# A change to a kernel

A Trainium2 kernel in raw Bass. Each change is traced through the code before it is run; then its result is given, and at the end why.

## The inputs

From the reference program:

~~~python
D_MODEL = 1024
BATCH = 1
SEQ = 512
DEPTH = 2
HEAD_DIM = 128
RET_HEADS = 4
MOBA_HEADS = 4
FOX_HEADS = 8
RET_WIDTH = RET_HEADS * HEAD_DIM
MOBA_WIDTH = MOBA_HEADS * HEAD_DIM
FOX_WIDTH = FOX_HEADS * HEAD_DIM
RET_CHUNK = 128
MOBA_BLOCK = 256
MOBA_TOPK = 3
MOBA_Q_CHUNK = 32
FOX_Q_BLOCK = 128
N_REL_BUCKETS = 32
REL_MAX_DISTANCE = 128
ROPE_BASE = 10000.0
RMS_EPS = 1e-6
GN_EPS = 1e-5
NEG = -1e30
FFN_HIDDEN = ((8 * D_MODEL + 3 * 256 - 1) // (3 * 256)) * 256
N_EVEN = (DEPTH + 1) // 2
N_ODD = DEPTH // 2
EVEN_IN = 4 * RET_WIDTH + 3 * MOBA_WIDTH
ODD_IN = 3 * FOX_WIDTH + FOX_HEADS
kernel_name = "hybrid_retention_moba_fox_block"
_drawn_inputs = setup_inputs
def setup_inputs(seed: int = 0) -> dict:
    key = jax.random.key(seed)
    ks = jax.random.split(key, 15)
    f32 = jnp.float32
    def w(k, shape, fan_in):
        return jax.random.normal(k, shape, f32) * (fan_in ** -0.5)
    def gain(k, shape):
        return 1.0 + 0.05 * jax.random.normal(k, shape, f32)
    return {
        "x": jax.random.normal(ks[0], (BATCH, SEQ, D_MODEL), f32),
        "rel_bias": 0.5 * jax.random.normal(ks[1], (N_REL_BUCKETS, MOBA_HEADS), f32),
        "norm_mix_pre": gain(ks[2], (DEPTH, D_MODEL)),
        "norm_mix_post": gain(ks[3], (DEPTH, D_MODEL)),
        "norm_ffn_pre": gain(ks[4], (DEPTH, D_MODEL)),
        "norm_ffn_post": gain(ks[5], (DEPTH, D_MODEL)),
        "even_w_in": w(ks[6], (N_EVEN, D_MODEL, EVEN_IN), D_MODEL),
        "even_gn": gain(ks[7], (N_EVEN, RET_WIDTH)),
        "even_w_out": w(ks[8], (N_EVEN, RET_WIDTH + MOBA_WIDTH, D_MODEL), RET_WIDTH + MOBA_WIDTH),
        "odd_w_in": w(ks[9], (N_ODD, D_MODEL, ODD_IN), D_MODEL),
        "odd_b_forget": 2.0 + 0.5 * jax.random.normal(ks[10], (N_ODD, FOX_HEADS), f32),
        "odd_w_out": w(ks[11], (N_ODD, FOX_WIDTH, D_MODEL), FOX_WIDTH),
        "ffn_w_in": w(ks[12], (DEPTH, D_MODEL, 2 * FFN_HIDDEN), D_MODEL),
        "ffn_w_out": w(ks[13], (DEPTH, FFN_HIDDEN, D_MODEL), FFN_HIDDEN),
    }
def setup_inputs(seed=0):
    import zlib
    import numpy as np
    out = dict(_drawn_inputs(seed))
    spreads = {}
    factors = {}
    for name, (base, spread) in spreads.items():
        noise = np.random.default_rng([zlib.crc32(name.encode()), seed]).standard_normal(out[name].shape)
        drawn = base * np.exp(spread * noise) if base else spread * noise
        out[name] = __import__('jax').numpy.asarray(drawn.astype(out[name].dtype))
    for name, factor in factors.items():
        out[name] = (out[name] * factor).astype(out[name].dtype)
    return out
~~~

## The kernel

This version passes the check below. Parts that the changes do not touch are left out, as marked.

~~~python
from contextlib import ExitStack
import numpy as np
import concourse.bass as bass
from concourse import mybir
F32 = mybir.dt.float32
F32R = mybir.dt.float32r
BF16 = mybir.dt.bfloat16
ALU = mybir.AluOpType
ACT = mybir.ActivationFunctionType
AX_X = mybir.AxisListType.X
P = 128
SEQ, DIM, HEAD = 512, 1024, 128
TILES = SEQ // P
KT = DIM // P
RET, MOBA, FOX = 4, 4, 8
HIDDEN = 2816
FT = HIDDEN // P
BUCKETS = 32
MOBA_BLOCK, MOBA_TOPK = 256, 3
assert SEQ // MOBA_BLOCK <= MOBA_TOPK
NEG = -1e30
RMS_EPS, GN_EPS = 1e-6, 1e-5
SCALE = HEAD ** -0.5
DIFFS = SEQ + P
QUERY_ORDER = (3, 0, 2, 1)
RING = 8
AHEAD = 4
CHUNK = 1024
# ... lines 29 to 35 left out
QK1 = FOUT0 + FT
GATE1 = QK1 + 2 * FOX
V1 = GATE1 + 1
OUT1 = V1 + 8
FIN1 = OUT1 + 8
FOUT1 = FIN1 + 2 * FT
N_CHUNKS = FOUT1 + FT
AFTER = [QK0, FIN0, QK1, FIN1, N_CHUNKS]
def build(nc, x_in, weights, norms, gn_gain, rel_bias, forget_bias, ident_in, mask_in, decay_in,
          rotary_in, onehot_in, select_in, out):
    x_tiles = x_in.rearrange("(t p) d -> t p d", p=P)
    out_tiles = out.rearrange("(t p) d -> t p d", p=P)
    bias_rows = nc.dram_tensor("bias_rows", [MOBA, P, DIFFS], F32, kind="Internal")
    with ExitStack() as ctx:
        def sb(name, shape, dt=F32):
            return ctx.enter_context(nc.sbuf_tensor(name, shape, dt))
        def sem(name):
            return ctx.enter_context(nc.semaphore(name))
        arena_at = (nc.sbuf_base + 31) // 32 * 32 + 32
        sb("arena", [P, 90 * 256 + 8])
        def arena(name, shape, kib, dt=F32):
            return nc.alloc_sbuf_tensor_at(name, shape, dt, offset=arena_at + kib * 1024)
        ret_qk = arena("ret_qk", [P, 2 * RET, SEQ], 0)
# ... lines 59 to 62 left out
        decay = arena("decay", [P, RET, SEQ], 56)
        rel = arena("rel", [P, MOBA, SEQ], 64)
        gn = arena("gn", [P, RET * HEAD], 72)
        probs_t = arena("probs_t", [P, 2, TILES, SEQ], 74)
        rotary = arena("rotary", [P, 2, SEQ], 74)
        turned = arena("turned", [P, SEQ], 78)
        onehot = arena("onehot", [P, DIFFS], 80)
        bias_row = arena("bias_row", [P, DIFFS], 83)
        rel_table = arena("rel_table", [P, MOBA], 86)
        fox_qk = arena("fox_qk", [P, 2 * FOX, SEQ], 0)
        fox_v = arena("fox_v", [P, TILES, FOX * HEAD], 32)
        minus_f = arena("minus_f", [P, FOX, SEQ], 48)
        select = arena("select", [P, FOX * P], 64)
        select_r = arena("select_r", [P, FOX * P], 68, F32R)
        f_hi = arena("f_hi", [P, SEQ], 72, F32R)
        f_lo = arena("f_lo", [P, SEQ], 74, F32R)
        gate_work = arena("gate_work", [P, 5, SEQ], 78)
        prod_hi = arena("prod_hi", [P, FT, SEQ], 0, F32R)
        prod_lo = arena("prod_lo", [P, FT, SEQ], 44, F32R)
        x = sb("x", [P, TILES, DIM])
        h_hi = sb("h_hi", [P, KT, SEQ], F32R)
        h_lo = sb("h_lo", [P, KT, SEQ], F32R)
        raw_at = (nc.sbuf_base + 31) // 32 * 32
        w_raw = sb("w_raw", [P, RING, CHUNK])
        w_lo = nc.alloc_sbuf_tensor_at("w_lo", [P, RING, CHUNK], F32R, offset=raw_at)
# ... lines 88 to 94 left out
        ident = sb("ident", [P, P])
# ... lines 96 to 101 left out
        minus_max, row_sum, row_rec = (sb(n, [P, units]) for n in ("minus_max", "row_sum", "row_rec"))
        forget_b = sb("forget_b", [P, 1])
        ps = ctx.enter_context(nc.psum_tensor("ps", [P, 8, SEQ], F32))
        raw_landed = [sem(f"raw_landed{i}") for i in range(RING)]
        hi_done, lo_done, chunk_used = sem("hi_done"), sem("lo_done"), sem("chunk_used")
        x_landed = [sem(f"x_landed{t}") for t in range(TILES)]
        ident_landed, tables_landed = sem("ident_landed"), sem("tables_landed")
        rel_in_landed, rotary_landed = sem("rel_in_landed"), sem("rotary_landed")
        gain_pre_landed, gain_post_landed = sem("gain_pre_landed"), sem("gain_post_landed")
        select_landed, select_ready = sem("select_landed"), sem("select_ready")
        y_done, post_summed, post_rstd, x_updated = (
            sem(n) for n in ("y_done", "post_summed", "post_rstd", "x_updated"))
        pre_summed, pre_rstd, normed, h_turned, h_hi_done, h_ready = (
            sem(n) for n in ("pre_summed", "pre_rstd", "normed", "h_turned", "h_hi_done", "h_ready"))
        evacuated, turned_parts = sem("evacuated"), sem("turned_parts")
        gate_done, gate_scaled = sem("gate_done"), sem("gate_scaled")
        moba_v_done, moba_v_read = sem("moba_v_done"), sem("moba_v_read")
        v_done, fox_v_read = sem("v_done"), sem("fox_v_read")
        rel_rows_done, rel_copied, rel_stored, rel_landed = (
            sem(n) for n in ("rel_rows_done", "rel_copied", "rel_stored", "rel_landed"))
        forget_logit, forget_log, f_ready, f_spread = (
            sem(n) for n in ("forget_logit", "forget_log", "f_ready", "f_spread"))
        ret_scored, ret_decayed, ret_out, ret_centred, ret_summed, ret_rstd, ret_normed, ret_y = (
            sem(n) for n in ("ret_scored", "ret_decayed", "ret_out", "ret_centred", "ret_summed",
                             "ret_rstd", "ret_normed", "ret_y"))
        scored, logits, exped, probs, probs_turned, probs_t_ready = (
            sem(n) for n in ("scored", "logits", "exped", "probs", "probs_turned", "probs_t_ready"))
        head_done, head_hi, head_ready = sem("head_done"), sem("head_hi"), sem("head_ready")
        silu_done, product_done, product_hi, product_ready = (
            sem(n) for n in ("silu_done", "product_done", "product_hi", "product_ready"))
        vec_step, act_step, pool_step = sem("vec_step"), sem("act_step"), sem("pool_step")
        last_summed = sem("last_summed")
        stored = sem("stored")
        block = ctx.enter_context(nc.Block())
        def cols(t, n=1):
            return slice(t * P, (t + n) * P)
        @block.sync
        def _(sp):
            sp.dma_start(x[:, 0], x_tiles[0]).then_inc(x_landed[0], 16)
            sp.dma_start(x[:, 1], x_tiles[1]).then_inc(x_landed[1], 16)
            sp.dma_start(onehot[0:BUCKETS + 1, :], onehot_in).then_inc(rel_in_landed, 16)
            sp.dma_start(rel_table[0:BUCKETS + 1, :], rel_bias).then_inc(rel_in_landed, 16)
            sp.dma_start(w_raw[:, 0], weights[0]).then_inc(raw_landed[0], 16)
# ... lines 145 to 148 left out
            sp.dma_start(w_raw[:, 3], weights[3]).then_inc(raw_landed[3], 16)
            sp.dma_start(rotary[:], rotary_in).then_inc(rotary_landed, 16)
            for i in range(AHEAD, RING):
                sp.dma_start(w_raw[:, i], weights[i]).then_inc(raw_landed[i], 16)
# ... lines 153 to 166 left out
        def _(pool):
            steps = [0]
            def low(c, group=0):
                pool.wait_ge(hi_done, group * RING + (c + 1))
                nc.gpsimd.tensor_tensor(w_lo[:, c % RING], w_raw[:, c % RING],
                                        w_hi[:, c % RING].bitcast(F32), ALU.subtract).then_inc(lo_done, 1)
            def lows(c0, c1):
                n = (c1 - c0) // RING
# ... lines 175 to 179 left out
                for c in range(c0, c1):
                    low(c)
            def own(ins):
                steps[0] += 1
                ins.then_inc(pool_step, 1)
                pool.wait_ge(pool_step, steps[0])
            def rstd(to, of, size, eps, done):
                own(nc.gpsimd.tensor_scalar(of, of, 1.0 / size, eps, ALU.mult, ALU.add))
                nc.gpsimd.tensor_tensor(to, of, minus_half[:, 0:of.shape[1]], ALU.pow).then_inc(done, 1)
            def post_rstds(b, t):
                q = 4 * (b - 1) + t
                if b:
                    pool.wait_ge(post_summed, q + 1)
                    rstd(rstd_post[:, q:q + 1], sum_post[:, q:q + 1], DIM, RMS_EPS, post_rstd)
            def pre_rstds(b, t):
                q = 4 * b + t
                if b < 4:
                    pool.wait_ge(pre_summed, q + 1)
                    rstd(rstd_pre[:, q:q + 1], sum_pre[:, q:q + 1], DIM, RMS_EPS, pre_rstd)
            def boundary(b):
                for t in range(2):
                    post_rstds(b, t)
                    pre_rstds(b, t)
                post_rstds(b, 2)
                if b == 0:
                    low(0)
                    low(1)
                pre_rstds(b, 2)
                post_rstds(b, 3)
                if b == 0:
                    low(2)
                pre_rstds(b, 3)
                if b == 0:
                    low(3)
# ... lines 214 to 248 left out
        def _(act):
            steps = [0]
            def own(ins):
                steps[0] += 1
                ins.then_inc(act_step, 1)
                act.wait_ge(act_step, steps[0])
            def high(c, group=0):
                act.wait_ge(raw_landed[c % RING], group * 16 + 16 * (c // RING + 1))
                nc.scalar.activation(w_hi[:, c % RING], w_raw[:, c % RING], ACT.Copy).then_inc(hi_done, 1)
            def highs(c0, c1):
                n = (c1 - c0) // RING
                if n > 1:
                    with nc.scalar.Fori(0, n) as g:
                        for i in range(RING):
                            high(c0 + i, g)
                    c0 += n * RING
                for c in range(c0, c1):
                    high(c)
# ... lines 267 to 291 left out
            def turned_high(b, t):
                act.wait_ge(h_turned, 4 * b + t + 1)
                nc.scalar.activation(h_hi[:, :, cols(t)],
                                     ps[:, 2 * t:2 * t + 2, :].rearrange("p a (k s) -> p (a k) s", s=P),
                                     ACT.Copy).then_inc(h_hi_done, 1)
            def boundary(b):
                def sums(t, post, pre):
                    if post and b:
                        sum_post_squares(b, t)
                    if pre and b < 4:
                        sum_pre_squares(b, t)
                sums(0, True, True)
                sums(1, True, True)
                sums(2, True, False)
                if b == 0:
                    high(0)
                if b < 4:
                    turned_high(b, 0)
                    turned_high(b, 1)
                if b == 0:
                    high(1)
                    high(2)
                sums(2, False, True)
                if b == 0:
                    high(3)
                sums(3, True, True)
                if b < 4:
                    turned_high(b, 2)
                    turned_high(b, 3)
                if 0 < b < 3:
                    act.wait_ge(normed, 4 * b + 4)
                    act.dma_start(gain_pre[:], norms[b + 1, 0].partition_broadcast(P)).then_inc(gain_pre_landed, 16)
                if 0 < b < 4:
                    act.wait_ge(x_updated, 4 * b)
                    act.dma_start(gain_post[:], norms[b, 1].partition_broadcast(P)).then_inc(gain_post_landed, 16)
            def head_high(hd):
                act.wait_ge(head_done, hd + 1)
                nc.scalar.activation(h_hi[:, hd % KT, :], ps[:, 5 + 2 * (hd % 2), :], ACT.Copy).then_inc(head_hi, 1)
            def attention(heads, unit0, head0, also={}):
                n_units = TILES * heads
                for n in range(n_units + 7):
                    if n < n_units:
                        u, i = unit0 + n, QUERY_ORDER[n % TILES]
                        act.wait_ge(logits, u + 1)
                        nc.scalar.activation(work[:, n % 4, 0:(i + 1) * P], work[:, n % 4, 0:(i + 1) * P],
                                             ACT.Exp, bias=minus_max[:, u:u + 1], scale=-1.0,
                                             accum_out=row_sum[:, u:u + 1]).then_inc(exped, 1)
                    m = n - 3
                    if 0 <= m < n_units:
                        h, i, u = m // TILES, QUERY_ORDER[m % TILES], unit0 + m
                        act.wait_ge(probs_turned, u + 1)
                        if h >= 2:
                            act.wait_ge(head_done, head0 + h - 1)
                        elif unit0 == 0:
                            act.wait_ge(ret_out, RET - 1 + h)
                        nc.scalar.activation(probs_t[:, h % 2, 0:i + 1, cols(i)],
                                             ps[:, 4 + 2 * (u % 2), 0:(i + 1) * P].rearrange("p (j q) -> p j q", q=P),
                                             ACT.Copy).then_inc(probs_t_ready, 1)
                    m = n - 6
                    if m >= 0 and m % TILES == 3:
                        head_high(head0 + m // TILES)
                    if n in also:
                        also[n]()
            def ffn(c0, tile0):
                def pair(p, gate_bank, group=0, step=0):
                    at = group * step
                    c = c0 + 2 * p
                    high(c + AHEAD + 2, group)
                    high(c + AHEAD + 3, group)
                    act.wait_ge(chunk_used, group * RING + (c + 2))
                    if tile0 + p >= 2:
                        act.wait_ge(product_done, at + (tile0 + p - 1))
                    nc.scalar.activation(work[:, p % 2, :], ps[:, gate_bank, :], ACT.Silu).then_inc(silu_done, 1)
                    act.wait_ge(product_done, at + (tile0 + p + 1))
                    nc.scalar.activation(prod_hi[:, at + p, :] if step else prod_hi[:, p, :],
                                         work[:, 2 + p % 2, :], ACT.Copy).then_inc(product_hi, 1)
                high(c0 + AHEAD)
                high(c0 + AHEAD + 1)
                pair(0, 0)
                pair(1, 2)
                with nc.scalar.Fori(0, (FT - 2) // 4) as g:
                    for p in range(2, 6):
                        pair(p, 1 + 4 * (p % 2), g, 4)
            act.dma_start(ident[:], ident_in).then_inc(ident_landed, 16)
            act.dma_start(gain_pre[:], norms[0, 0].partition_broadcast(P)).then_inc(gain_pre_landed, 16)
            boundary(0)
            act.dma_start(decay[:], decay_in).then_inc(tables_landed, 16)
            act.dma_start(gn[:], gn_gain.partition_broadcast(P)).then_inc(tables_landed, 16)
            act.dma_start(masks[:], mask_in).then_inc(tables_landed, 16)
            act.dma_start(forget_b[0:FOX, :], forget_bias).then_inc(tables_landed, 16)
            highs(QK0 + AHEAD, QK0 + 12)
            act.wait_ge(rel_copied, 1)
            act.dma_start(bias_rows.ap(), bias_row[0:MOBA, :].unsqueeze(1).to_broadcast([MOBA, P, DIFFS])).then_inc(rel_stored, 16)
            highs(QK0 + 12, RV0 + 4)
            act.wait_ge(rel_stored, 16)
# ... lines 387 to 391 left out
            def squares_of(h):
                act.wait_ge(ret_centred, h + 1)
                for t in range(TILES):
                    n = TILES * h + t
                    if n:
                        act.wait_ge(ret_summed, n)
                    nc.scalar.activation(squares[:, 0:P], ret_y_rows[:, h, cols(t)], ACT.Square,
                                         accum_out=gn_sum[:, n:n + 1]).then_inc(ret_summed, 1)
            def copy_moba_v(t):
                if t < TILES - 1:
                    act.wait_ge(moba_v_done, t + 1)
                else:
                    act.wait_ge(chunk_used, OUT0)
                nc.scalar.activation(moba_v[:, t, :], ps[:, 5 + 2 * (t % 2), :], ACT.Copy).then_inc(moba_v_read, 1)
# ... lines 406 to 410 left out
            def last_squares():
                squares_of(3)
                copy_moba_v(3)
            def load_gains():
                act.wait_ge(head_done, RET)
                act.dma_start(gain_post[:], norms[0, 1].partition_broadcast(P)).then_inc(gain_post_landed, 16)
                act.dma_start(gain_pre[:], norms[1, 0].partition_broadcast(P)).then_inc(gain_pre_landed, 16)
            attention(MOBA, 0, RET, {
                1: lambda: copy_moba_v(2), 2: last_squares, 4: lambda: head_high(0),
                5: lambda: head_high(1), 7: lambda: head_high(2), 8: lambda: head_high(3),
                9: lambda: high(OUT0 + 3), 14: load_gains})
            highs(OUT0 + 4, FIN0 + AHEAD)
            boundary(1)
            ffn(FIN0, 0)
            highs(FOUT0 + AHEAD + 2, QK1 + AHEAD)
            boundary(2)
            act.dma_start(select[0:FOX, :], select_in).then_inc(select_landed, 16)
            highs(QK1 + AHEAD, GATE1 + 7)
            act.wait_ge(forget_logit, 1)
            own(nc.scalar.activation(gate_work[0:FOX, 3, :], gate_work[0:FOX, 2, :], ACT.Exp))
            nc.scalar.activation(gate_work[0:FOX, 2, :], gate_work[0:FOX, 3, :], ACT.Ln, bias=1.0).then_inc(forget_log, 1)
            highs(GATE1 + 7, OUT1 + 6)
            def copy_v(*tiles):
                for t in tiles:
                    if t < TILES - 1:
                        act.wait_ge(v_done, t + 1)
                    else:
                        act.wait_ge(chunk_used, OUT1)
                    nc.scalar.activation(fox_v[:, t, SEQ:2 * SEQ], ps[:, 4 + t, :], ACT.Copy).then_inc(fox_v_read, 1)
            attention(FOX, TILES * MOBA, KT, {2: lambda: copy_v(0, 2), 3: lambda: copy_v(1, 3)})
            highs(OUT1 + 6, FIN1 + AHEAD)
# ... lines 442 to 459 left out
        def _(vec):
            steps = [0]
            def own(ins):
                steps[0] += 1
                ins.then_inc(vec_step, 1)
                vec.wait_ge(vec_step, steps[0])
            def post(b, t):
# ... lines 467 to 474 left out
                own(nc.vector.scalar_tensor_tensor(
                    out=row, in0=ps[:, 2 * t:2 * t + 2, :].rearrange("p a s -> p (a s)"),
                    scalar=rstd_post[:, q:q + 1], in1=gain_post[:], op0=ALU.mult, op1=ALU.mult))
                nc.vector.tensor_tensor(x[:, t], x[:, t], row, ALU.add).then_inc(x_updated, 1)
            def pre(b, t):
                q = 4 * b + t
# ... lines 481 to 487 left out
                nc.vector.scalar_tensor_tensor(
                    out=row, in0=x[:, t], scalar=rstd_pre[:, q:q + 1], in1=gain_pre[:],
                    op0=ALU.mult, op1=ALU.mult).then_inc(normed, 1)
            def turned_low(b, t):
                vec.wait_ge(h_hi_done, 4 * b + t + 1)
                nc.vector.tensor_tensor(
                    h_lo[:, :, cols(t)], ps[:, 2 * t:2 * t + 2, :].rearrange("p a (k s) -> p (a k) s", s=P),
                    h_hi[:, :, cols(t)].bitcast(F32), ALU.subtract).then_inc(h_ready, 1)
            def boundary(b):
                if b in (2, 4):
                    vec.wait_ge(product_ready, FT * b // 2)
                if b:
                    post(b, 0)
                if b < 4:
                    pre(b, 0)
                if b:
                    post(b, 1)
                if b < 4:
                    pre(b, 1)
                    turned_low(b, 0)
                if b:
                    post(b, 2)
                if b < 4:
                    turned_low(b, 1)
                if b == 0:
                    vec.wait_ge(rel_rows_done, 2)
                    nc.vector.tensor_copy(bias_row[0:MOBA, :].rearrange("h (a s) -> h a s", a=2),
                                          ps[0:MOBA, 6:8, 0:DIFFS // 2]).then_inc(rel_copied, 1)
                if b < 4:
                    pre(b, 2)
                if b:
                    post(b, 3)
                if b < 4:
                    pre(b, 3)
                    turned_low(b, 2)
                    turned_low(b, 3)
            def evacuate(to, bank, scale=None):
                if scale is None:
                    ins = nc.vector.tensor_copy(to, ps[:, bank, :])
                else:
                    ins = nc.vector.tensor_scalar(to, ps[:, bank, :], scale, None, ALU.mult)
                ins.then_inc(evacuated, 1)
            def head_low(hd):
                vec.wait_ge(head_hi, hd + 1)
                nc.vector.tensor_tensor(h_lo[:, hd % KT, :], ps[:, 5 + 2 * (hd % 2), :],
                                        h_hi[:, hd % KT, :].bitcast(F32), ALU.subtract).then_inc(head_ready, 1)
            def attention(heads, unit0, head0, table, also={}):
                n_units = TILES * heads
                for n in range(n_units + 8):
                    if n < n_units:
                        u, h, i = unit0 + n, n // TILES, QUERY_ORDER[n % TILES]
                        vec.wait_ge(scored, u + 1)
                        if n >= 4:
                            vec.wait_ge(probs_turned, u - 3)
                        nc.vector.tensor_tensor_reduce(
                            work[:, n % 4, 0:(i + 1) * P], ps[:, u % 4, 0:(i + 1) * P], table(h, i),
                            -1.0, float(np.finfo(np.float32).max), ALU.add, ALU.min,
                            minus_max[:, u:u + 1]).then_inc(logits, 1)
                    m = n - 1
                    if 0 <= m < n_units:
                        u, i = unit0 + m, QUERY_ORDER[m % TILES]
                        vec.wait_ge(exped, u + 1)
                        own(nc.vector.reciprocal(row_rec[:, u:u + 1], row_sum[:, u:u + 1]))
                        nc.vector.tensor_scalar(work[:, m % 4, 0:(i + 1) * P], work[:, m % 4, 0:(i + 1) * P],
                                                row_rec[:, u:u + 1], None, ALU.mult).then_inc(probs, 1)
                    m = n - 7
                    if m >= 0 and m % TILES == 3:
                        head_low(head0 + m // TILES)
                    if n in also:
                        also[n]()
            def ffn(c0, tile0):
                def pair(p, up_bank, group=0, step=0):
                    at = group * step
                    vec.wait_ge(silu_done, at + (tile0 + p + 1))
                    if tile0 + p >= 2:
                        vec.wait_ge(product_ready, at + (tile0 + p - 1))
                    nc.vector.tensor_tensor(work[:, 2 + p % 2, :], work[:, p % 2, :], ps[:, up_bank, :],
                                            ALU.mult).then_inc(product_done, 1)
                    vec.wait_ge(product_hi, at + (tile0 + p + 1))
                    tile = at + p if step else p
                    nc.vector.tensor_tensor(prod_lo[:, tile, :], work[:, 2 + p % 2, :],
                                            prod_hi[:, tile, :].bitcast(F32), ALU.subtract).then_inc(product_ready, 1)
                pair(0, 1)
                pair(1, 3)
                with nc.vector.Fori(0, (FT - 2) // 2) as g:
                    pair(2, 3, g, 2)
                    pair(3, 7, g, 2)
            boundary(0)
            vec.wait_ge(rotary_landed, 16)
            for i in range(2 * RET):
                vec.wait_ge(chunk_used, QK0 + i + 1)
                to, bank = ret_qk[:, i, :], ps[:, i % 4, :]
                nc.vector.tensor_tensor(to, bank, rotary[:, 0, :], ALU.mult).then_inc(turned_parts, 1)
                if i:
                    vec.wait_ge(evacuated, i)
                nc.vector.tensor_tensor(turned[0:64, :], ps[64:128, i % 4, :], rotary[64:128, 1, :],
                                        ALU.mult).then_inc(turned_parts, 1)
                nc.vector.tensor_tensor(turned[64:128, :], ps[0:64, i % 4, :], rotary[0:64, 1, :],
                                        ALU.mult).then_inc(turned_parts, 1)
                vec.wait_ge(turned_parts, 3 * (i + 1))
                nc.vector.tensor_tensor(to, to, turned[:], ALU.add).then_inc(evacuated, 1)
            for i in range(2 * MOBA):
                vec.wait_ge(chunk_used, QK0 + 2 * RET + i + 1)
# ... lines 591 to 596 left out
            def decays(h):
                for j in range(TILES):
                    vec.wait_ge(ret_scored, 4 * h + j + 1)
                    if h >= 2:
                        vec.wait_ge(ret_out, h - 1)
                    nc.vector.tensor_tensor(probs_t[:, h % 2, j, 0:SEQ - j * P], ps[:, j, 0:SEQ - j * P],
                                            decay[:, h, 0:SEQ - j * P], ALU.mult).then_inc(ret_decayed, 1)
            def by_tile(row):
                return row.rearrange("p (t d) -> p t d", d=HEAD)
            def centre(h):
                bank, mean = by_tile(ps[:, 4 + 2 * (h % 2), :]), gn_mean[:, 4 * h:4 * h + 4]
                vec.wait_ge(ret_out, h + 1)
                own(nc.vector.tensor_reduce(mean, bank, AX_X, ALU.add))
                own(nc.vector.tensor_scalar(mean, mean, 1.0 / HEAD, None, ALU.mult))
                nc.vector.tensor_tensor(by_tile(ret_y_rows[:, h, :]), bank, mean.unsqueeze(2).to_broadcast([P, TILES, HEAD]),
                                        ALU.subtract).then_inc(ret_centred, 1)
            def norm(h):
                y = by_tile(ret_y_rows[:, h, :])
                vec.wait_ge(ret_rstd, h + 1)
                vec.wait_ge(ret_centred, h + 1)
                nc.vector.tensor_tensor(
                    y, y, gn_rstd[:, 4 * h:4 * h + 4].unsqueeze(2).to_broadcast([P, TILES, HEAD]),
                    ALU.mult).then_inc(ret_normed, 1)
            for h in range(RET):
                decays(h)
# ... lines 622 to 628 left out
            boundary(1)
            ffn(FIN0, 0)
            boundary(2)
            first = 2 * (RET + MOBA) + TILES
            for scale, g0 in ((SCALE, 0), (None, FOX // 4)):
                with nc.vector.Fori(g0, g0 + FOX // 4) as g:
                    for i in range(4):
                        vec.wait_ge(chunk_used, g * 4 + (QK1 + i + 1))
                        evacuate(fox_qk[:, g * 4 + i, :], i, scale)
            vec.wait_ge(select_landed, 16)
            nc.vector.tensor_copy(select_r[0:FOX, :], select[0:FOX, :]).then_inc(select_ready, 1)
            z, low, neg, one, total = (gate_work[0:FOX, n, :] for n in range(5))
            vec.wait_ge(chunk_used, GATE1 + 1)
            own(nc.vector.tensor_scalar(z, ps[0:FOX, 4, :], forget_b[0:FOX, :], None, ALU.add))
            own(nc.vector.tensor_copy(low, ps[32:32 + FOX, 4, :]))
            own(nc.vector.tensor_tensor(z, z, low, ALU.add))
            own(nc.vector.tensor_scalar(low, z, 0.0, None, ALU.min))
            nc.vector.scalar_tensor_tensor(out=neg, in0=low, scalar=2.0, in1=z, op0=ALU.mult,
                                           op1=ALU.subtract).then_inc(forget_logit, 1)
            vec.wait_ge(forget_log, 1)
            own(nc.vector.tensor_tensor(z, low, neg, ALU.subtract))
            own(nc.vector.memset(one, 1.0))
            own(nc.vector.tensor_tensor_scan(total, one, z, 0.0, ALU.mult, ALU.add))
            own(nc.vector.tensor_copy(f_hi[0:FOX, :], total))
            nc.vector.tensor_tensor(f_lo[0:FOX, :], total, f_hi[0:FOX, :].bitcast(F32), ALU.subtract).then_inc(f_ready, 1)
            vec.wait_ge(chunk_used, V1 + 4)
            for t in range(TILES):
                evacuate(fox_v[:, t, 0:SEQ], t)
            for h in range(FOX):
                vec.wait_ge(f_spread, h + 1)
                evacuate(minus_f[:, h, :], h % TILES)
            attention(FOX, TILES * MOBA, KT, lambda h, i: minus_f[:, h, 0:(i + 1) * P])
            boundary(3)
            ffn(FIN1, FT)
            vec.wait_ge(product_ready, 2 * FT)
            for t in range(TILES - 1):
                post(4, t)
            vec.wait_ge(x_updated, 14)
            for half in range(2):
                at = slice(half * SEQ, (half + 1) * SEQ)
# ... lines 669 to 671 left out
            for half in range(2):
                at = slice(half * SEQ, (half + 1) * SEQ)
                nc.vector.scalar_tensor_tensor(
                    out=x[:, TILES - 1, at], in0=work[:, 2 + half, :], scalar=rstd_post[:, 15:16],
                    in1=x[:, TILES - 1, at], op0=ALU.mult, op1=ALU.add).then_inc(x_updated, 1)
        @block.tensor
        def _(pe):
            mm = nc.tensor.matmul
            def exact(to, held, moved, start, stop):
                mm(to, held[0], moved[0], start=start, stop=False)
                mm(to, held[0], moved[1], start=False, stop=False)
                return mm(to, held[1], moved[0], start=False, stop=stop)
            def column_chunk(c, bank, at=slice(0, SEQ)):
                for k in range(KT):
                    last = exact(ps[:, bank, at], [w[:, c % RING, cols(k)] for w in (w_hi, w_lo)],
                                 [h[:, k, at] for h in (h_hi, h_lo)], k == 0, k == KT - 1)
                return last
            def row_chunk(c, k0, n_k, banks, tiles=range(TILES), source=(h_hi, h_lo), done=None):
                for kk in range(2):
                    k = k0 + kk
                    for t in tiles:
                        last = exact(ps[:, banks[t], :], [s[:, k, cols(t)] for s in source],
                                     [w[:, c % RING, kk * SEQ:(kk + 1) * SEQ] for w in (w_hi, w_lo)],
                                     k == 0, k == n_k - 1)
                        if done is not None and k == n_k - 1 and t < TILES - 1:
                            last.then_inc(done, 1)
                return last
# ... lines 699 to 706 left out
            def first_columns(b):
# ... lines 708 to 716 left out
                for i in range(AHEAD):
                    column_chunk(c0 + i, i, slice(SEQ // 2, SEQ)).then_inc(chunk_used, 1)
            def rows(c0, n, n_k, banks, source=(h_hi, h_lo), ready=None, k0=0):
                for i in range(n):
                    if ready is not None:
                        ready(k0 + 2 * i + 1)
                    pe.wait_ge(lo_done, c0 + i + 1)
                    row_chunk(c0 + i, k0 + 2 * i, n_k, banks, source=source).then_inc(chunk_used, 1)
            def last_rows(b, k0, n_k, banks, source=(h_hi, h_lo)):
                c0 = AFTER[b] - 4
                for t in range(TILES):
# ... lines 728 to 738 left out
            def filler(heads, unit0, c0):
                def tile(t):
                    if t == 0:
                        pe.wait_ge(logits, unit0 + TILES * heads)
                        pe.wait_ge(lo_done, c0 + 1)
                    row_chunk(c0, 0, KT, halves[0], (t,))
                last = TILES * heads
                return {last + 1: lambda: tile(0), last + 2: lambda: tile(1)}
            def project_out(b, c0, head0):
                def ready(k):
                    pe.wait_ge(head_ready, head0 + k + 1)
                row_chunk(c0, 0, KT, halves[0], (2, 3)).then_inc(chunk_used, 1)
                rows(c0 + 1, 3, KT, halves[0], ready=ready, k0=2)
                last_rows(b, 0, KT, halves[1])
            def ffn(b, c_in, c_out, tile0):
                first_columns(b)
                with nc.tensor.Fori(0, (2 * FT - AHEAD) // RING) as g:
                    for i in range(RING):
                        p = (AHEAD + i) // 2
                        pe.wait_ge(product_done, g * 4 + (tile0 + p - 1 + i % 2))
                        pe.wait_ge(lo_done, g * RING + (c_in + AHEAD + i + 1))
                        column_chunk((c_in + AHEAD + i) % RING, 2 * (i % 4) + 1).then_inc(chunk_used, 1)
                def ready(k):
                    pe.wait_ge(product_ready, tile0 + k + 1)
                source = (prod_hi, prod_lo)
                rows(c_out, FT // 2, FT, halves[0], source, ready)
                rows(c_out + FT // 2, FT // 2 - 4, FT, halves[1], source)
                last_rows(b + 1, FT - 8, FT, halves[1], source)
            def attention(heads, unit0, head0, q, k, v, masked, also={}, part=None):
                n_units = TILES * heads
                for n in range(n_units + 6 if part != 0 else TILES):
                    if n < n_units and (n >= TILES or part != 1):
                        u, h, i = unit0 + n, n // TILES, QUERY_ORDER[n % TILES]
                        if n >= 4:
                            pe.wait_ge(logits, u - 3)
                        elif masked:
                            pe.wait_ge(evacuated, first + 2 * FOX + TILES + TILES + n + 1)
                        else:
                            pe.wait_ge(ret_decayed, 4 * (RET - 1) + n + 1)
                        last = mm(ps[:, u % 4, 0:(i + 1) * P], q[:, h, cols(i)], k[:, h, 0:(i + 1) * P],
                                  start=True, stop=True)
                        if masked:
                            last = mm(ps[:, u % 4, cols(i)], masks[:, 0:P], masks[:, P:2 * P],
                                      start=False, stop=True, skip_group_check=True)
                        last.then_inc(scored, 1)
                    if part == 0:
                        continue
                    m = n - 3
                    if 0 <= m < n_units:
                        u, i = unit0 + m, QUERY_ORDER[m % TILES]
                        pe.wait_ge(probs, u + 1)
                        if u >= 2:
                            pe.wait_ge(probs_t_ready, u - 1)
                            if masked and m < 2:
                                pe.wait_ge(fox_v_read, m + 1)
                        else:
                            pe.wait_ge(ret_centred, RET - 1 + u)
                        for j in range(i + 1):
                            last = nc.tensor.transpose(ps[:, 4 + 2 * (u % 2), cols(j)],
                                                       work[:, m % 4, cols(j)], ident[:])
                        last.then_inc(probs_turned, 1)
                    m = n - 5
                    if m >= 0 and m % TILES == 3:
                        h, hd = m // TILES, head0 + m // TILES
                        pe.wait_ge(probs_t_ready, unit0 + m + 1)
                        if hd >= 2:
                            pe.wait_ge(head_ready, hd - 1)
                        if hd == KT:
                            pe.wait_ge(fox_v_read, TILES)
                        for j in range(TILES):
                            last = mm(ps[:, 5 + 2 * (hd % 2), j * P:SEQ], v[:, j, h * HEAD:(h + 1) * HEAD],
                                      probs_t[:, h % 2, j, j * P:SEQ], start=j == 0, stop=j == TILES - 1)
                        last.then_inc(head_done, 1)
                    if n in also:
                        also[n]()
            pe.wait_ge(ident_landed, 16)
            def warm(n):
                for _ in range(n):
                    mm(ps[:, 7, 0:P], ident[:], ident[:], start=True, stop=True)
# ... lines 818 to 822 left out
            for half in range(2):
                mm(ps[0:MOBA, 6 + half, 0:DIFFS // 2], rel_table[0:BUCKETS + 1, :],
                   onehot[0:BUCKETS + 1, half * (DIFFS // 2):(half + 1) * (DIFFS // 2)],
                   start=True, stop=True).then_inc(rel_rows_done, 1)
            first_columns(0)
            for c in range(QK0 + AHEAD, RV0):
                pe.wait_ge(evacuated, c - QK0 - 3)
                pe.wait_ge(lo_done, c + 1)
                column_chunk(c, (c - QK0) % 4).then_inc(chunk_used, 1)
            rows(RV0, 4, KT, [4, 5, 6, 7])
            pe.wait_ge(evacuated, RV0)
            rows(RG0, 4, KT, [0, 1, 2, 3])
            pe.wait_ge(evacuated, RV0 + TILES)
# ... lines 836 to 846 left out
            def ret_scores(h):
                for j in range(TILES):
                    if h >= 1:
                        pe.wait_ge(ret_decayed, 4 * (h - 1) + j + 1)
                    else:
                        pe.wait_ge(gate_done, j + 1)
                    mm(ps[:, j, 0:SEQ - j * P], ret_qk[:, RET + h, cols(j)], ret_qk[:, h, j * P:SEQ],
                       start=True, stop=True).then_inc(ret_scored, 1)
            def ret_output(h):
                pe.wait_ge(ret_decayed, 4 * h + 4)
# ... lines 857 to 881 left out
            def last_output():
                moba_values(2)
                ret_output(3)
# ... lines 885 to 892 left out
            for c in range(QK1 + AHEAD, GATE1):
                pe.wait_ge(evacuated, first + c - QK1 - 3)
                pe.wait_ge(lo_done, c + 1)
                column_chunk(c, (c - QK1) % 4).then_inc(chunk_used, 1)
            pe.wait_ge(lo_done, GATE1 + 1)
            for k in range(KT):
                mm(ps[:, 4, :], w_hi[:, GATE1 % RING, cols(k)], h_hi[:, k, :], start=k == 0, stop=False)
                last = mm(ps[:, 4, :], w_hi[:, GATE1 % RING, cols(k)], h_lo[:, k, :], start=False, stop=k == KT - 1)
            last.then_inc(chunk_used, 1)
            pe.wait_ge(evacuated, first + 2 * FOX)
            rows(V1, 4, KT, [0, 1, 2, 3])
            pe.wait_ge(f_ready, 1)
            pe.wait_ge(select_ready, 1)
            def spread(h):
                pe.wait_ge(evacuated, first + 2 * FOX + h + 1)
                mm(ps[:, h % TILES, :], select_r[0:FOX, cols(h)], f_hi[0:FOX, :], start=True, stop=False)
                mm(ps[:, h % TILES, :], select_r[0:FOX, cols(h)], f_lo[0:FOX, :],
                   start=False, stop=True).then_inc(f_spread, 1)
            def fox(part):
                attention(FOX, TILES * MOBA, KT, fox_qk[:, 0:FOX], fox_qk[:, FOX:2 * FOX], fox_v, True,
                          filler(FOX, TILES * MOBA, OUT1), part)
            for i in range(3):
                rows(V1 + 4 + i, 1, KT, [4, 5, 6, 7], k0=2 * i)
                for h in ((0, 1), (2, 3), (4, 5, 6, 7))[i]:
                    spread(h)
            fox(0)
            pe.wait_ge(lo_done, V1 + 8)
            row_chunk(V1 + 7, 6, KT, [4, 5, 6, 7], done=v_done).then_inc(chunk_used, 1)
            fox(1)
            project_out(3, OUT1, KT)
            ffn(3, FIN1, FOUT1, FT)
def constants():
    f32 = np.float32
    ident = np.eye(P, dtype=f32)
    mask = np.where(np.arange(P)[None, :] > np.arange(P)[:, None], NEG, 0.0)
    gap = np.arange(SEQ)[None, :] - np.arange(P)[:, None]
    log_g = np.log1p(-(2.0 ** (-5.0 - np.arange(RET))))
    decay = np.where(gap[:, None, :] >= 0, np.exp(log_g[None, :, None] * np.maximum(gap, 0)[:, None, :]), 0.0)
    inv = np.power(f32(10000.0), -np.arange(0, HEAD, 2, dtype=f32) / f32(HEAD)).astype(f32)
    angle = (np.arange(SEQ, dtype=f32)[None, :] * inv[:, None]).astype(f32).astype(np.float64)
    cos, sin = np.cos(angle), np.sin(angle)
    rotary = np.stack([np.concatenate([cos, cos]), np.concatenate([sin, -sin])], axis=1)
    rel = SEQ - 1 - np.arange(DIFFS)
    n = np.maximum(rel, 0)
    exact = BUCKETS // 2
    large = exact + (np.log(np.maximum(n, 1).astype(f32) / exact) / np.log(128 / exact)
                     * (BUCKETS - exact)).astype(np.int32)
    bucket = np.where(n < exact, n, np.minimum(large, BUCKETS - 1))
    onehot = np.zeros((BUCKETS + 1, DIFFS), f32)
    onehot[bucket, np.arange(DIFFS)] = rel >= 0
    onehot[BUCKETS] = np.where(rel < 0, NEG, 0.0)
    select = -np.repeat(np.eye(FOX, dtype=f32), P, axis=1)
    return ident, mask, (decay * SCALE).astype(f32), rotary.astype(f32), onehot, select
def column_chunks(w):
    n = w.shape[1] // P
    return w.reshape(KT, P, n, P).transpose(2, 1, 0, 3).reshape(n, P, KT * P)
def row_chunks(w):
    k, n = w.shape[0] // (2 * P), w.shape[1] // SEQ
    return w.reshape(k, 2, P, n, SEQ).transpose(3, 0, 2, 1, 4).reshape(n * k, P, 2 * SEQ)
def ffn_chunks(w_in, w_out):
    both = np.stack([column_chunks(w_in[:, :HIDDEN]), column_chunks(w_in[:, HIDDEN:])], axis=1)
    return [both.reshape(2 * FT, P, CHUNK), row_chunks(w_out)]
def kernel(x, rel_bias, norm_mix_pre, norm_mix_post, norm_ffn_pre, norm_ffn_post, even_w_in, even_gn,
# ... lines 956 to 967 left out
        row_chunks(even[:, 4 * rw + 2 * mw:]), row_chunks(a(even_w_out)[0]),
        *ffn_chunks(ffn_in[0], ffn_out[0]),
        column_chunks(odd[:, :2 * fw]), column_chunks(gate), row_chunks(odd[:, 2 * fw:3 * fw]),
        row_chunks(a(odd_w_out)[0]),
        *ffn_chunks(ffn_in[1], ffn_out[1]),
    ])
    assert stream.shape == (N_CHUNKS, P, CHUNK)
    pre = [a(norm_mix_pre)[0], a(norm_ffn_pre)[0], a(norm_mix_pre)[1], a(norm_ffn_pre)[1]]
    post = [a(norm_mix_post)[0], a(norm_ffn_post)[0], a(norm_mix_post)[1], a(norm_ffn_post)[1]]
    ident, mask, decay, rotary, onehot, select = constants()
    arrays = {
        "x_in": a(x)[0],
        "weights": stream,
        "norms": np.stack([np.stack(pre), np.stack(post)], axis=1),
        "gn_gain": a(even_gn)[0],
        "rel_bias": np.concatenate([a(rel_bias), np.ones((1, MOBA), np.float32)]),
        "forget_bias": a(odd_b_forget)[0][:, None],
        "ident_in": ident,
        "mask_in": np.concatenate([ident, mask], axis=1).astype(ml_dtypes.bfloat16),
        "decay_in": decay,
        "rotary_in": rotary,
        "onehot_in": onehot,
        "select_in": select,
    }
    nc = bacc.Bacc("TRN2", target_bir_lowering=False, num_devices=1, dynamic_dma_scratch_size=1024)
    arrays = {n: np.ascontiguousarray(v) for n, v in arrays.items()}
    args = {n: nc.dram_tensor(n, v.shape, mybir.dt.from_np(v.dtype), kind="ExternalInput").ap()
            for n, v in arrays.items()}
    out = nc.dram_tensor("out", (SEQ, DIM), F32, kind="ExternalOutput").ap()
    build(nc, **args, out=out)
    result = run_bass_kernel_spmd(nc, [arrays], core_ids=[0])
    return result.results[0]["out"].reshape(1, SEQ, DIM)
~~~

## The check

Each version is built for the chip and then run in the instruction-level simulator with its race detector on. The run must end, and the outputs must be finite and agree with the reference within bounds. A version can fail by a data race, a semaphore race, a deadlock, NaN or inf, wrong values, a read of memory that it has not written, or a refusal by the build. The simulator fills memory that was never written with NaN and refuses most reads of bytes that still belong to an earlier tile.

## Change 1, to the kernel above

~~~diff
--- before.py
+++ after.py
@@ -42,10 +42,11 @@
 N_CHUNKS = FOUT1 + FT
 AFTER = [QK0, FIN0, QK1, FIN1, N_CHUNKS]
 def build(nc, x_in, weights, norms, gn_gain, rel_bias, forget_bias, ident_in, mask_in, decay_in,
-          rotary_in, onehot_in, select_in, out):
+          rotary_in, onehot_in, out):
     x_tiles = x_in.rearrange("(t p) d -> t p d", p=P)
     out_tiles = out.rearrange("(t p) d -> t p d", p=P)
     bias_rows = nc.dram_tensor("bias_rows", [MOBA, P, DIFFS], F32, kind="Internal")
+    forget_rows = nc.dram_tensor("forget_rows", [FOX, SEQ], F32, kind="Internal")
     with ExitStack() as ctx:
         def sb(name, shape, dt=F32):
             return ctx.enter_context(nc.sbuf_tensor(name, shape, dt))
@@ -72,10 +73,6 @@
         fox_qk = arena("fox_qk", [P, 2 * FOX, SEQ], 0)
         fox_v = arena("fox_v", [P, TILES, FOX * HEAD], 32)
         minus_f = arena("minus_f", [P, FOX, SEQ], 48)
-        select = arena("select", [P, FOX * P], 64)
-        select_r = arena("select_r", [P, FOX * P], 68, F32R)
-        f_hi = arena("f_hi", [P, SEQ], 72, F32R)
-        f_lo = arena("f_lo", [P, SEQ], 74, F32R)
         gate_work = arena("gate_work", [P, 5, SEQ], 78)
         prod_hi = arena("prod_hi", [P, FT, SEQ], 0, F32R)
         prod_lo = arena("prod_lo", [P, FT, SEQ], 44, F32R)
@@ -108,7 +105,6 @@
         ident_landed, tables_landed = sem("ident_landed"), sem("tables_landed")
         rel_in_landed, rotary_landed = sem("rel_in_landed"), sem("rotary_landed")
         gain_pre_landed, gain_post_landed = sem("gain_pre_landed"), sem("gain_post_landed")
-        select_landed, select_ready = sem("select_landed"), sem("select_ready")
         y_done, post_summed, post_rstd, x_updated = (
             sem(n) for n in ("y_done", "post_summed", "post_rstd", "x_updated"))
         pre_summed, pre_rstd, normed, h_turned, h_hi_done, h_ready = (
@@ -119,8 +115,8 @@
         v_done, fox_v_read = sem("v_done"), sem("fox_v_read")
         rel_rows_done, rel_copied, rel_stored, rel_landed = (
             sem(n) for n in ("rel_rows_done", "rel_copied", "rel_stored", "rel_landed"))
-        forget_logit, forget_log, f_ready, f_spread = (
-            sem(n) for n in ("forget_logit", "forget_log", "f_ready", "f_spread"))
+        forget_logit, forget_log, f_ready, f_stored, f_landed = (
+            sem(n) for n in ("forget_logit", "forget_log", "f_ready", "f_stored", "f_landed"))
         ret_scored, ret_decayed, ret_out, ret_centred, ret_summed, ret_rstd, ret_normed, ret_y = (
             sem(n) for n in ("ret_scored", "ret_decayed", "ret_out", "ret_centred", "ret_summed",
                              "ret_rstd", "ret_normed", "ret_y"))
@@ -424,12 +420,16 @@
             ffn(FIN0, 0)
             highs(FOUT0 + AHEAD + 2, QK1 + AHEAD)
             boundary(2)
-            act.dma_start(select[0:FOX, :], select_in).then_inc(select_landed, 16)
             highs(QK1 + AHEAD, GATE1 + 7)
             act.wait_ge(forget_logit, 1)
             own(nc.scalar.activation(gate_work[0:FOX, 3, :], gate_work[0:FOX, 2, :], ACT.Exp))
             nc.scalar.activation(gate_work[0:FOX, 2, :], gate_work[0:FOX, 3, :], ACT.Ln, bias=1.0).then_inc(forget_log, 1)
-            highs(GATE1 + 7, OUT1 + 6)
+            high(GATE1 + 7)
+            act.wait_ge(f_ready, 1)
+            act.dma_start(forget_rows.ap(), gate_work[0:FOX, 4, :]).then_inc(f_stored, 16)
+            act.wait_ge(f_stored, 16)
+            act.dma_start(minus_f[:], forget_rows.ap().partition_broadcast(P)).then_inc(f_landed, 16)
+            highs(GATE1 + 8, OUT1 + 6)
             def copy_v(*tiles):
                 for t in tiles:
                     if t < TILES - 1:
@@ -635,9 +635,7 @@
                     for i in range(4):
                         vec.wait_ge(chunk_used, g * 4 + (QK1 + i + 1))
                         evacuate(fox_qk[:, g * 4 + i, :], i, scale)
-            vec.wait_ge(select_landed, 16)
-            nc.vector.tensor_copy(select_r[0:FOX, :], select[0:FOX, :]).then_inc(select_ready, 1)
-            z, low, neg, one, total = (gate_work[0:FOX, n, :] for n in range(5))
+            z, low, neg, one, minus_total = (gate_work[0:FOX, n, :] for n in range(5))
             vec.wait_ge(chunk_used, GATE1 + 1)
             own(nc.vector.tensor_scalar(z, ps[0:FOX, 4, :], forget_b[0:FOX, :], None, ALU.add))
             own(nc.vector.tensor_copy(low, ps[32:32 + FOX, 4, :]))
@@ -646,17 +644,13 @@
             nc.vector.scalar_tensor_tensor(out=neg, in0=low, scalar=2.0, in1=z, op0=ALU.mult,
                                            op1=ALU.subtract).then_inc(forget_logit, 1)
             vec.wait_ge(forget_log, 1)
-            own(nc.vector.tensor_tensor(z, low, neg, ALU.subtract))
+            own(nc.vector.tensor_tensor(z, neg, low, ALU.subtract))
             own(nc.vector.memset(one, 1.0))
-            own(nc.vector.tensor_tensor_scan(total, one, z, 0.0, ALU.mult, ALU.add))
-            own(nc.vector.tensor_copy(f_hi[0:FOX, :], total))
-            nc.vector.tensor_tensor(f_lo[0:FOX, :], total, f_hi[0:FOX, :].bitcast(F32), ALU.subtract).then_inc(f_ready, 1)
+            nc.vector.tensor_tensor_scan(minus_total, one, z, 0.0, ALU.mult, ALU.add).then_inc(f_ready, 1)
             vec.wait_ge(chunk_used, V1 + 4)
             for t in range(TILES):
                 evacuate(fox_v[:, t, 0:SEQ], t)
-            for h in range(FOX):
-                vec.wait_ge(f_spread, h + 1)
-                evacuate(minus_f[:, h, :], h % TILES)
+            vec.wait_ge(f_landed, 16)
             attention(FOX, TILES * MOBA, KT, lambda h, i: minus_f[:, h, 0:(i + 1) * P])
             boundary(3)
             ffn(FIN1, FT)
@@ -772,7 +766,7 @@
                         if n >= 4:
                             pe.wait_ge(logits, u - 3)
                         elif masked:
-                            pe.wait_ge(evacuated, first + 2 * FOX + TILES + TILES + n + 1)
+                            pe.wait_ge(evacuated, first + 2 * FOX + n + 1)
                         else:
                             pe.wait_ge(ret_decayed, 4 * (RET - 1) + n + 1)
                         last = mm(ps[:, u % 4, 0:(i + 1) * P], q[:, h, cols(i)], k[:, h, 0:(i + 1) * P],
@@ -901,20 +895,11 @@
             last.then_inc(chunk_used, 1)
             pe.wait_ge(evacuated, first + 2 * FOX)
             rows(V1, 4, KT, [0, 1, 2, 3])
-            pe.wait_ge(f_ready, 1)
-            pe.wait_ge(select_ready, 1)
-            def spread(h):
-                pe.wait_ge(evacuated, first + 2 * FOX + h + 1)
-                mm(ps[:, h % TILES, :], select_r[0:FOX, cols(h)], f_hi[0:FOX, :], start=True, stop=False)
-                mm(ps[:, h % TILES, :], select_r[0:FOX, cols(h)], f_lo[0:FOX, :],
-                   start=False, stop=True).then_inc(f_spread, 1)
             def fox(part):
                 attention(FOX, TILES * MOBA, KT, fox_qk[:, 0:FOX], fox_qk[:, FOX:2 * FOX], fox_v, True,
                           filler(FOX, TILES * MOBA, OUT1), part)
-            for i in range(3):
-                rows(V1 + 4 + i, 1, KT, [4, 5, 6, 7], k0=2 * i)
-                for h in ((0, 1), (2, 3), (4, 5, 6, 7))[i]:
-                    spread(h)
+            pe.wait_ge(forget_logit, 1)
+            rows(V1 + 4, 3, KT, [4, 5, 6, 7])
             fox(0)
             pe.wait_ge(lo_done, V1 + 8)
             row_chunk(V1 + 7, 6, KT, [4, 5, 6, 7], done=v_done).then_inc(chunk_used, 1)
@@ -941,8 +926,7 @@
     onehot = np.zeros((BUCKETS + 1, DIFFS), f32)
     onehot[bucket, np.arange(DIFFS)] = rel >= 0
     onehot[BUCKETS] = np.where(rel < 0, NEG, 0.0)
-    select = -np.repeat(np.eye(FOX, dtype=f32), P, axis=1)
-    return ident, mask, (decay * SCALE).astype(f32), rotary.astype(f32), onehot, select
+    return ident, mask, (decay * SCALE).astype(f32), rotary.astype(f32), onehot
 def column_chunks(w):
     n = w.shape[1] // P
     return w.reshape(KT, P, n, P).transpose(2, 1, 0, 3).reshape(n, P, KT * P)
@@ -974,7 +958,7 @@
     assert stream.shape == (N_CHUNKS, P, CHUNK)
     pre = [a(norm_mix_pre)[0], a(norm_ffn_pre)[0], a(norm_mix_pre)[1], a(norm_ffn_pre)[1]]
     post = [a(norm_mix_post)[0], a(norm_ffn_post)[0], a(norm_mix_post)[1], a(norm_ffn_post)[1]]
-    ident, mask, decay, rotary, onehot, select = constants()
+    ident, mask, decay, rotary, onehot = constants()
     arrays = {
         "x_in": a(x)[0],
         "weights": stream,
@@ -987,7 +971,6 @@
         "decay_in": decay,
         "rotary_in": rotary,
         "onehot_in": onehot,
-        "select_in": select,
     }
     nc = bacc.Bacc("TRN2", target_bir_lowering=False, num_devices=1, dynamic_dma_scratch_size=1024)
     arrays = {n: np.ascontiguousarray(v) for n, v in arrays.items()}
~~~

### Trace

**Step 1. The diff in order.**
- `build` loses `select_in`, and a DRAM tensor `forget_rows` [8, 512] is added.
- The arena names `select`, `select_r`, `f_hi`, `f_lo` (64 to 76 KiB) go.
- Semaphores `select_landed`, `select_ready`, `f_spread` go; `f_stored`, `f_landed` come.
- Scalar queue: the select load goes. After `high(GATE1 + 7)` come a wait on `f_ready`, a store of `gate_work[0:FOX, 4]`, a wait on `f_stored`, and a broadcast load into `minus_f`; then `highs(GATE1 + 8, OUT1 + 6)`.
- Vector: the select copy goes, the log-gate sign is turned, the scan itself raises `f_ready`, eight evacuations go, and a wait on `f_landed` comes.
- Tensor: the first four score waits drop by TILES, `spread` and its two waits go, `wait_ge(forget_logit, 1)` comes, and three `rows` calls become one.
- Host: the `select` constant and its array go.

**Step 2. Values.** Is the sign still right? `low = min(z,0)` and `neg = 2*low - z = -|z|`. ACT writes exp(neg) to row 3 and ln(1 + row 3) to row 2, which is `neg`. Log-sigmoid is low − neg. The old scan summed that, and `select = -eye` negated it in the spread. The new `tensor_tensor(z, neg, low, subtract)` is minus log-sigmoid; `tensor_tensor_scan(minus_total, one, z, 0.0, mult, add)` accumulates 1*state + z. So row 4 holds the same −F, without the hi/lo split. The values agree.

**Step 3. Operands of the scan.** `z` is written by an `own` instruction, and `one` by an `own` memset. The Trainium skill (VectorE: DVE Perf Modes) warns that the drain does not protect a same-engine read after write; `own` waits on `vec_step` for both. The memset overwrites row 3, which ACT's Ln reads; `vec.wait_ge(forget_log, 1)` follows that Ln. Both inputs start at partition 0. Closed.

**Step 4. The DRAM round trip.** The store reads row 4 after `act.wait_ge(f_ready, 1)`, and the scan increments on its own completion. The load reads `forget_rows`; could it run before the store lands? Being on one queue would not order them: the skill's DMA: Bandwidth & Descriptors asks for a wait on the full completion count. `act.wait_ge(f_stored, 16)` stands between, and only one DMA increments that semaphore. Shapes: [8, 512] out, then `partition_broadcast(P)` gives [128, 8, 512], equal to `minus_f`. Each partition takes 4096 contiguous floats, 16 KiB, far from the descriptor limit. The destination names each byte once.

**Step 5. Does the load overwrite live bytes?** `minus_f` lies at 48 to 64 KiB. `fox_qk` fills 0 to 32 and `fox_v` 32 to 48, so neither meets it. The earlier tenant is `prod_lo` (44 to 88), read by the tensor engine in FOUT0. `f_ready` comes after the vector's `wait_ge(chunk_used, GATE1 + 1)`, and those matmuls precede chunk GATE1 in an engine whose matmuls complete in order. Closed. The later tenant is `prod_lo` of the second FFN, written by the vector engine after attention and `boundary(3)`, long past its own `f_landed` wait.

**Step 6. Readers of `minus_f`.** The only reader is `table(h, i)` in the vector attention. `vec.wait_ge(f_landed, 16)` precedes it; one DMA raises that semaphore to 16. All eight heads and 512 columns are written, so no unwritten byte is read.

**Step 7. `gate_work` against `probs_t`.** `gate_work` spans 78 to 88 KiB, `probs_t` 74 to 90. Fox heads 0 and 1 write `probs_t` on ACT with no head wait. Could that hit the store's source, or the scan's rows? ACT has already passed `f_ready` (scan finished with rows 0, 3, 4) and `f_stored` = 16 (row 4 read). Rows 1 and 2 are last read by the `own` subtract. Closed.

**Step 8. PSUM banks 0 to 3.** `first` is 2*8 + 4 = 20. The `fox_qk` evacuations bring the count to 36, and `evacuate(fox_v[:, t], t)` gives 37 to 40 for banks 0 to 3. The first four units are u = 16 to 19, banks 0 to 3, with new waits 36 + n + 1 = 37, 38, 39, 40. Each waits exactly for its bank's evacuation. The old constant added TILES + TILES because banks were reused by `f_spread` products, which no longer exist. The printed lines hold no later wait with those eight counts; `first_columns` and `last_rows` are partly left out.

**Step 9. Bank 4.** The gate matmul writes `ps[:, 4, :]`, which the vector reads at partitions 0 to 7 and 32 to 39. `rows(V1 + 4, ...)` restarts bank 4. The removed `f_ready` wait used to cover this. Now `pe.wait_ge(forget_logit, 1)` does: both reads of bank 4 are `own` instructions ahead of the instruction that raises it. Merging the rows keeps the chunks: i = 0, 1, 2 give k0 = 0, 2, 4 and `lo_done` V1+5 to V1+7; V1+7 then takes k = 6, 7 with stop. Closed.

**Step 10. Deadlock.** ACT halts on `f_ready` with chunks through GATE1+7 = V1+6 already raised high. `f_ready` needs `forget_log` (issued earlier on ACT) and chunk GATE1 used. Does high(GATE1+7) need something held back? It needs raw slot reuse, and its ring predecessor is GATE1−1, used before the gate chunk. The tensor engine needs through V1+6 for the three rows, all available. Chunk V1+7 is raised after `f_stored`. The vector meets chunk_used V1+4, evacuates four banks, and waits for a load that depends on nothing after it. The tensor's `fox(0)` needs counts 37 to 40, raised before the `f_landed` wait. No cycle. The removed `highs` range had 8 chunks, n = 1, so it was unrolled; 1 + 7 gives the same order. The reload lines in `sp` and `lows` are partly left out, yet the chunk order they follow is unchanged.

**Step 11. Later copies.** `v_done`, `copy_v` and `fox_v_read` are unchanged: transposes for m = 0, 1 in banks 4 and 6 wait for reads 1 and 2, matching `copy_v(0, 2)`. The `f_hi` and `f_lo` names have no printed user left, nor does `select`. The host passes the `args` dict without `select_in`, matching the signature.

**Step 12. Forecast.** No fault emerges. The riskiest access is the broadcast load from `forget_rows` into `minus_f`, closed by `act.wait_ge(f_stored, 16)` before it and `vec.wait_ge(f_landed, 16)` after it; next is bank 4, closed by `pe.wait_ge(forget_logit, 1)`. The remainder of doubt lies in omitted lines. A pass is expected.

Verdict before the run: it passes the check (chance of passing: 92 in 100).

### Result

The version passed the check. It also gave the right result on a Trainium2 chip.

## Why change 1 passed

A near version failed with a data race:

~~~text
PsumBankConflict: PSUM bank conflict (core 0): PE WRITE(ps) and the earlier DVE READ(ps) both use PSUM bank 4, partitions 0-31, and nothing orders them: the earlier instruction is DVE instruction #250 and engine PE is only synchronized with DVE instructions through #249.
[cut]
~~~

From that version to this one:

~~~diff
--- before.py
+++ after.py
@@ -899,4 +899,5 @@
                 attention(FOX, TILES * MOBA, KT, fox_qk[:, 0:FOX], fox_qk[:, FOX:2 * FOX], fox_v, True,
                           filler(FOX, TILES * MOBA, OUT1), part)
+            pe.wait_ge(forget_logit, 1)
             rows(V1 + 4, 3, KT, [4, 5, 6, 7])
             fox(0)
~~~

The easiest place to break was PSUM bank 4. The gate product lies there, and the vector engine reads it with `own(nc.vector.tensor_scalar(z, ps[0:FOX, 4, :], ...))` and `own(nc.vector.tensor_copy(low, ps[32:32 + FOX, 4, :]))`. The next tensor write to that bank is `rows(V1 + 4, 3, KT, [4, 5, 6, 7])`. Before the change, `pe.wait_ge(f_ready, 1)` stood ahead of it; that wait went with the spread.

`pe.wait_ge(forget_logit, 1)` replaces it. The `scalar_tensor_tensor` that raises `forget_logit` is issued only after `vec_step` confirms both reads.

The near version lacks exactly that line. Its last printed vector wait before the write is `pe.wait_ge(evacuated, first + 2 * FOX)`, count 36, which covers the `fox_qk` evacuations only. The message fits: a PE write against DVE read #250, ordered only through #249, on bank 4, partitions 0-31. Likely #250 is the `tensor_scalar`, since the other read starts at partition 32, and #249 the last `fox_qk` evacuation.

The deciding rule is in the message and in the Trainium skill's PSUM page: two engines on one bank and quadrant need an order. By that page an overlap on the chip raises `PSUM_COLLISION`; the near version on a chip is not run.

The trace in hindsight. The forecast was right. Step 9 decided it: it named bank 4, the lost `f_ready` cover and the `forget_logit` wait, and the near version's message confirms that hazard. Recounted: `first` is 20, the four score waits are 37 to 40, `GATE1 + 7` is `V1 + 6`, and the old `highs` range held 8 chunks against 1 + 7 now. Step 1 is false in one count: the four score waits drop by `TILES + TILES`, that is 8, not by TILES; step 8 has it right. 

Step 12 ranked the DRAM round trip above bank 4; no run shows that pair without its waits. Step 8 left `first_columns` and `last_rows` open, and step 10 rested on the partly left-out `sp` and `lows` lines for chunk order. The pass settles for this build that those lines make no deadlock; the chip run gave the right result.

To carry over. When a change removes a wait along with the work it served, list every later write to a PSUM bank that the wait also protected, and find a semaphore raised after the last read of that bank by the other engine.
